# A change to a kernel

A Trainium2 kernel in Tile for eight cores. Each change is traced through the code before it is run; then its result is given, and at the end why.

## The inputs

From the reference program:

~~~python
D_MODEL = 2048
BATCH = 1
SEQ = 256
DEPTH = 1
PLE_DIM = 256
EPS = 1e-6
SSM_WIDTH = D_MODEL // 2
SSM_GROUP = 16
SSM_GROUPS = SSM_WIDTH // SSM_GROUP
SSM_STATE = 64
DT_MIN = 1e-3
DT_MAX = 1e-1
N_HEADS = 8
N_KV_HEADS = 2
HEAD_DIM = 128
ATTN_WIDTH = N_HEADS * HEAD_DIM
Q_LORA_RANK = 512
IDX_HEADS = 16
IDX_DIM = 64
TOPK_MAX = 256
Q_BLOCK = 128
IN_SIZES = (SSM_WIDTH, SSM_WIDTH, Q_LORA_RANK, N_KV_HEADS * HEAD_DIM, N_KV_HEADS * HEAD_DIM,
            ATTN_WIDTH, IDX_DIM, IDX_HEADS, D_MODEL, D_MODEL)
IN_WIDTH = sum(IN_SIZES)
kernel_name = "hybrid_s5_dsa_gated_block"
~~~

The reference program's inputs, by name, type and shape, before any split over the cores:

~~~text
x: bfloat16 [1, 256, 2048]
p: bfloat16 [1, 1, 256, 256]
g_mix: bfloat16 [1, 2048]
w_in: bfloat16 [1, 2048, 8272]
g_q: bfloat16 [1, 512]
w_uq: bfloat16 [1, 512, 1024]
w_uq_idx: bfloat16 [1, 512, 1024]
g_kidx: bfloat16 [1, 64]
a_re: bfloat16 [1, 64, 64]
a_im: bfloat16 [1, 64, 64]
log_dt: bfloat16 [1, 64]
b_re: bfloat16 [1, 64, 64, 16]
b_im: bfloat16 [1, 64, 64, 16]
c_re: bfloat16 [1, 64, 16, 64]
c_im: bfloat16 [1, 64, 16, 64]
d_skip: bfloat16 [1, 1024]
w_glu: bfloat16 [1, 1024, 2048]
w_ssm_out: bfloat16 [1, 1024, 2048]
w_attn_out: bfloat16 [1, 1024, 2048]
w_o: bfloat16 [1, 2048, 2048]
g_ple: bfloat16 [1, 2048]
w_ple_gate: bfloat16 [1, 2048, 2048]
w_ple: bfloat16 [1, 256, 2048]
g_ple_post: bfloat16 [1, 2048]
g_final: bfloat16 [2048]
~~~

## The kernel

This version passes the check below. Parts that the changes do not touch are left out, as marked.

~~~python
from concourse import mybir
import concourse.bass as bass
BF = mybir.dt.bfloat16
F32 = mybir.dt.float32
I32 = mybir.dt.int32
AF = mybir.ActivationFunctionType
OP = mybir.AluOpType
AX = mybir.AxisListType
ET = mybir.EngineType
EPS = 1e-6
MAGIC = 12582912.0
BIG = 1.0e30
MARK = -3.0e38
TWO_PI = 6.283185
RN = 2048.0 ** 0.5
G8 = [list(range(8))]
MESH = ("core_a", "core_b", "hbm")
def input_shard_spec():
    return {
        "x": (None, None, MESH),
        "a_re": (None, MESH, None),
        "a_im": (None, MESH, None),
        "log_dt": (None, MESH),
        "b_re": (None, MESH, None, None),
        "b_im": (None, MESH, None, None),
# ... lines 26 to 36 left out
    }
def kernel(tc, ins, outs):
    with tc.manual_schedule(engines={ET.PE, ET.Activation, ET.DVE, ET.Pool, ET.SP}):
        body(tc, ins, outs)
def body(tc, ins, outs):
    nc = tc.nc
    out = outs[0]
    V, S, P, T, Q = nc.vector, nc.scalar, nc.gpsimd, nc.tensor, nc.sync
    pid = nc.partition_id()
    group = {}
    def open_group(outs_, n):
        cm_ = tc.collective(replica_groups=G8, shared_outs=outs_, sems=n)
        cc = cm_.__enter__()
        group.update(cm=cm_, cc=cc, sems=list(cc.sems))
    def close_group():
        group["cm"].__exit__(None, None, None)
    def exchange(dst, src, **kw):
        cc, r = group["cc"], group["sems"].pop(0)
        inc = cc.remote_dma_broadcast_einops(dst, src, remote_sem=r, **kw)
        cc.wait_inc(r, inc, acquire=[dst])
    def allgather(dst, src):
        exchange(dst, src, repeat="R p f -> S p R f")
    def gate(dma, after):
        tc.add_manual_dep(dma.ins, after.ins.name,
                          mybir.DependencyInfo(mybir.DependencyClass.Sync, mybir.DependencyReason.DATA),
                          reason="dma order")
        return dma
    with tc.sbuf_pool(name="sb", bufs=1) as sb, tc.psum_pool(name="ps", bufs=6) as psp, \
            tc.psum_pool(name="pl", bufs=1) as psl:
        def ps(shape, dt=F32, name="ps"):
            return psp.tile(shape, dt, name=name, tag="ps")
        def sbt(shape, dt, name, tag=None):
            return sb.tile(shape, dt, name=name, tag=tag or name)
        winv = ins["w_in"][0].rearrange("(k p) n -> p k n", p=128)
        xs = sbt([128, 2, 256], BF, "xs")
        Q.dma_start(out=xs[:], in_=ins["x"][0].rearrange("(a p) f -> p a f", p=128))
        prg = sbt([16, 128], BF, "prg")
        ldt = sbt([4, 2], BF, "ldt")
        pra = sbt([8, 128], BF, "pra")
        S.dma_start(out=ldt[:], in_=ins["log_dt"][0].rearrange("(t g) -> t g", g=2))
        S.dma_start(out=prg[:], in_=ins["g_mix"][0].rearrange("(k p) -> k p", p=128))
        S.dma_start(out=pra[0:4, :], in_=ins["a_re"][0].rearrange("(t g) n -> t (g n)", g=2))
        S.dma_start(out=pra[4:8, :], in_=ins["a_im"][0].rearrange("(t g) n -> t (g n)", g=2))
        prq = sbt([4, 128], BF, "prq")
        S.dma_start(out=prq[:], in_=ins["g_q"][0].rearrange("(k p) -> k p", p=128))
        wq = sbt([128, 2, 8, 128], BF, "wq")
        wqv = ins["w_in"][0].rearrange("(r two p) n -> p two r n", two=2, p=128)
        for kk in range(2):
            for h in range(2):
                Q.dma_start(out=wq[:, kk, 4 * h:4 * h + 4, :], in_=wqv[:, kk, 4 * h:4 * h + 4, bass.ds(pid * 128 + 2048, 128)])
        crn = sbt([128, 2, 64], BF, "crn")
        Q.dma_start(out=crn[:, 0], in_=ins["c_re"][0].rearrange("g c n -> (g c) n"))
        Q.dma_start(out=crn[:, 1], in_=ins["c_im"][0].rearrange("g c n -> (g c) n"))
        brn = sbt([128, 2, 4, 16], BF, "brn")
        Q.dma_start(out=brn[:, 0], in_=ins["b_re"][0].rearrange("(t g) n c -> (g n) t c", g=2))
        Q.dma_start(out=brn[:, 1], in_=ins["b_im"][0].rearrange("(t g) n c -> (g n) t c", g=2))
        wk = sbt([128, 16, 80], BF, "wk")
        Q.dma_start(out=wk[:], in_=winv[:, :, 4096:4176])
        prb = sbt([8, 128], BF, "prb")
        V.memset(prb[:], 0.0)
        for g in range(2):
            Q.dma_start(out=prb[4:5, 64 * g:64 * g + 64], in_=ins["g_kidx"][0:1, :])
        Q.dma_start(out=prb[5:6, :], in_=ins["d_skip"][0:1, :])
        Q.dma_start(out=prb[6:8, :], in_=ins["g_ple"][0].rearrange("(k p) -> k p", p=128))
        wuqi = sbt([128, 4, 128], BF, "wuqi")
        Q.dma_start(out=wuqi[:], in_=ins["w_uq_idx"][0].rearrange("(k p) n -> p k n", p=128)[:, :, bass.ds(pid * 128, 128)])
        wuq = sbt([128, 4, 128], BF, "wuq")
        Q.dma_start(out=wuq[:], in_=ins["w_uq"][0].rearrange("(k p) n -> p k n", p=128)[:, :, bass.ds(pid * 128, 128)])
        xts = [sbt([128, 8, 256], BF, "xt0", "B"), sbt([128, 8, 256], BF, "xt1")]
        ssg = sbt([128, 8, 2], F32, "ssg")
        e1 = sbt([128, 8, 256], BF, "e1")
        e1l = sbt([128, 8, 256], BF, "e1l")
        kf = sbt([128, 8, 32], F32, "kf")
        e1q = sbt([128, 5, 8, 32], BF, "e1q")
        e2 = sbt([128, 8, 256], BF, "e2")
        ez = sbt([128, 8, 32], BF, "ez")
        e3a = sbt([128, 8, 256], BF, "e3a")
        e3b = sbt([128, 8, 8, 32], BF, "e3b")
        eag = sbt([128, 8, 2], F32, "eag")
        open_group([xts[0][:], xts[1][:], ssg[:], e1[:], e1l[:], kf[:], e1q[:], e2[:], ez[:], e3a[:], e3b[:]], 11)
        expo = sbt([128, 2], F32, "expo")
        V.memset(expo[:], -0.5)
        warm = sbt([128, 2], F32, "warm")
        S.activation(warm[:], expo[:], AF.Exp)
        onesf = sbt([128, 128], F32, "onesf")
        V.memset(onesf[:], 1.0)
        onesb = sbt([128, 512], BF, "onesb")
        idf = sbt([128, 128], F32, "idf")
        P.affine_select(out=idf[:], in_=onesf[:], pattern=[[-1, 128]], compare_op=OP.is_equal,
                        fill=0.0, base=0, channel_multiplier=1)
        V.memset(onesb[:], 1.0)
        idb = sbt([128, 128], BF, "idb")
        V.tensor_copy(idb[:], idf[:])
        jv = sbt([128, 5, 4], F32, "jv")
        P.iota(jv[:], pattern=[[1, 5], [0, 4]], base=0, channel_multiplier=0, allow_small_or_imprecise_dtypes=True)
        iot = sbt([128, 64], F32, "iot")
        P.iota(iot[:], pattern=[[4, 64]], base=0, channel_multiplier=0, allow_small_or_imprecise_dtypes=True)
        bd = sbt([128, 2, 4, 4, 2, 16], BF, "bd")
        kd = sbt([128, 3, 128], BF, "kd")
        sel4 = sbt([128, 32], F32, "sel4")
        P.tensor_add(sel4[:], idf[:, 0:32], idf[:, 32:64])
        P.tensor_add(sel4[:], sel4[:], idf[:, 64:96])
        P.tensor_add(sel4[:], sel4[:], idf[:, 96:128])
        nsel = sbt([32, 4, 32], BF, "nsel")
        P.tensor_scalar(nsel[:], idf[0:32, 0:32].unsqueeze(1).to_broadcast([32, 4, 32]), -BIG, None, OP.mult)
        m01 = sbt([32, 480], F32, "m01")
        V.memset(m01[:], 1.0)
        P.affine_select(out=m01[:], in_=m01[:], pattern=[[1, 480]], compare_op=OP.is_gt,
                        fill=0.0, base=-224, channel_multiplier=-1)
        nc01 = sbt([32, 256], F32, "nc01")
        P.tensor_copy(nc01[:], m01[:, bass.ds(224 - pid * 32, 256)])
        rep4 = sbt([128, 4, 32], F32, "rep4")
        P.tensor_copy(rep4[:], sel4[:].unsqueeze(1).to_broadcast([128, 4, 32]))
        V.memset(bd[:], 0.0)
        V.memset(kd[:], 0.0)
        par = sbt([128, 2], F32, "par")
        onec = sbt([128, 8], F32, "onec")
        V.tensor_reduce(onec[:].unsqueeze(2), idf[:].rearrange("p (a c) -> p a c", c=16), AX.X, OP.add)
        V.tensor_reduce(par[:].unsqueeze(2), onec[:].rearrange("p (t g) -> p g t", g=2), AX.X, OP.add)
        def junk(n):
            j_ps = ps([128, 512])
            for _ in range(n):
                T.matmul(j_ps[:], lhsT=onesb[:, 0:128], rhs=onesb[:], start=True, stop=True)
        def rsqrt_mean(dst, ssq, n, tmp):
            V.tensor_scalar(tmp, ssq, 1.0 / n, EPS, OP.mult, OP.add)
            P.tensor_tensor(dst, tmp, expo[:, 0:tmp.shape[1]], OP.pow)
        ssx = sbt([128, 2], F32, "ssx")
        sso = sbt([128, 2], F32, "sso")
        jk = sbt([128, 256], BF, "jk")
        ldr = sbt([4, 128], BF, "ldr")
        V.tensor_copy(ldr[:].rearrange("t (g n) -> t g n", g=2), ldt[:].unsqueeze(2).to_broadcast([4, 2, 64]))
        xsT = sbt([128, 2, 256], BF, "xsT")
        for kk in range(2):
            xt = ps([128, 256], BF)
            for a in range(2):
                T.transpose(xt[:, a * 128:(a + 1) * 128], xs[:, a, kk * 128:(kk + 1) * 128], idb[:])
            (V.tensor_copy if kk else S.copy)(xsT[:, kk, :], xt[:])
            allgather(xts[kk][:], xsT[:, kk, :])
        gm_ps = ps([128, 16], BF)
        T.transpose(gm_ps[:], prg[:], idb[0:16, 0:16])
        gmix = sbt([128, 16], F32, "gmix")
        gm2 = gmix[:].rearrange("p (r two) -> p two r", two=2)
        V.tensor_copy(gmix[:], gm_ps[:])
        pa_ps = ps([128, 16], BF)
        T.transpose(pa_ps[:, 0:8], pra[:], idb[0:8, 0:8])
        T.transpose(pa_ps[:, 8:12], ldr[:], idb[0:4, 0:4])
        T.transpose(pa_ps[:, 12:16], prq[:], idb[0:4, 0:4])
        gmc = sbt([128, 16], F32, "gmc")
        V.tensor_copy(gmc[:], pa_ps[:])
        junk(6)
        are, aim = gmc[:, 0:4], gmc[:, 4:8]
        dt_ = sbt([128, 4], F32, "dt_")
        t4 = sbt([128, 12, 4], F32, "t4")
        lamj = sbt([128, 5, 4], F32, "lamj")
        mg5 = sbt([128, 5, 4], F32, "mg5")
        lam, th, kk4, thr, fr, nr, den, ta, tb4, dr, di = (t4[:, i] for i in range(11))
        tu = sbt([128, 276], F32, "tu")
        tr = sbt([128, 276], F32, "tr")
        ag = sbt([128, 276], F32, "ag")
        xh = sbt([128, 16, 256], BF, "xh")
        wqs = sbt([128, 2, 2, 8, 128], BF, "wqs", "wga")
        sn = sbt([128, 2, 276], F32, "sn")
        gall = sbt([128, 8], F32, "gall")
        grole = sbt([128, 1], F32, "grole")
        kfs = sbt([128, 32], F32, "kfs")
        V.memset(gall[:], 1.0)
        V.memset(kfs[:], 0.0)
        V.tensor_copy(gall[:, 0:4], gmc[:, 12:16])
        V.tensor_copy(grole[:], gall[:, bass.ds(pid, 1)])
        for j in range(4):
            if j == 0:
                S.activation(dt_[:], gmc[:, 8:12], AF.Exp)
                P.tensor_mul(th, dt_[:], aim)
                P.tensor_mul(lam, dt_[:], are)
                P.tensor_scalar(kk4, th, 0.15915494309189535, MAGIC, OP.mult, OP.add)
                P.tensor_mul(lamj[:], jv[:], lam.unsqueeze(1).to_broadcast([128, 5, 4]))
                P.tensor_scalar(kk4, kk4, MAGIC, None, OP.subtract)
                P.tensor_mul(den, are, are)
                P.tensor_scalar(tb4, kk4, -6.28125, None, OP.mult)
# ... lines 216 to 222 left out
                P.tensor_scalar(fr, thr, 0.15915494309189535, None, OP.mult)
                P.tensor_mul(tu[:, 20:276].rearrange("p (t k) -> p t k", t=4), iot[:].unsqueeze(1).to_broadcast([128, 4, 64]),
                             fr.unsqueeze(2).to_broadcast([128, 4, 64]))
                P.tensor_mul(tu[:, 0:20].rearrange("p (j t) -> p j t", j=5), jv[:], fr.unsqueeze(1).to_broadcast([128, 5, 4]))
            for r_ in range(4 * (j % 2), 4 * (j % 2) + 4):
                gk = gm2[:, j // 2, r_:r_ + 1]
                if r_ % 4 == 3 and j < 3:
                    V.tensor_scalar(wqs[:, 0, j // 2, r_, :], wq[:, j // 2, r_, :], gk, None, OP.mult)
                else:
                    S.activation(wqs[:, 0, j // 2, r_, :], wq[:, j // 2, r_, :], AF.Copy, scale=gk)
            if j == 2:
                S.activation(mg5[:], lamj[:], AF.Exp)
            for r_ in range(4 * (j % 2), 4 * (j % 2) + 4):
                V.scalar_tensor_tensor(wqs[:, 1, j // 2, r_, :], wq[:, j // 2, r_, :], gm2[:, j // 2, r_:r_ + 1],
                                       wqs[:, 0, j // 2, r_, :], OP.mult, OP.subtract)
        for a in range(2):
            S.activation(jk[:], xs[:, a, :], AF.Square, accum_out=sso[:, a:a + 1])
        allgather(ssg[:], sso[:])
        q_ps = psl.tile([128, 256], F32, name="q_ps", tag="l")
        for kk in range(2):
            for r_ in range(8):
                for z in range(2):
                    T.matmul(q_ps[:], lhsT=wqs[:, z, kk, r_, :], rhs=xts[kk][:, r_, :],
                             start=(kk == 0 and r_ == 0 and z == 0), stop=(kk == 1 and r_ == 7 and z == 1))
        def xscale(eng, ks):
            for k in ks:
                if eng is S:
                    S.activation(xh[:, k, :], xts[k % 2][:, k // 2, :], AF.Copy, scale=gmix[:, k:k + 1])
                else:
                    V.tensor_scalar(xh[:, k, :], xts[k % 2][:, k // 2, :], gmix[:, k:k + 1], None, OP.mult)
        xof = sbt([128, 2, 8, 32], F32, "xof")
        xo = sbt([128, 2, 2, 8, 32], BF, "xo")
        rtmp = sbt([128, 2], F32, "rtmp")
        rst = sbt([128, 2], F32, "rst")
        def own(kk):
            V.tensor_mul(xof[:, kk], xts[kk][:, :, bass.ds(pid * 32, 32)], gm2[:, kk].unsqueeze(2).to_broadcast([128, 8, 32]))
        V.tensor_scalar(tr[:], tu[:], MAGIC, MAGIC, OP.add, OP.subtract)
        own(0)
        V.tensor_sub(ag[:], tr[:], tu[:])
        own(1)
        V.reciprocal(den, den)
        cd = sbt([128, 2, 2, 64], BF, "cd")
        for g in range(2):
            P.tensor_scalar(cd[:, :, g, :], crn[:], par[:, g:g + 1], None, OP.mult)
        S.activation(sn[:, 1, :], ag[:], AF.Sin, scale=0.5 * TWO_PI)
        S.activation(sn[:, 0, :], ag[:], AF.Sin, scale=-TWO_PI)
        P.tensor_mul(dr, are, den)
        P.tensor_mul(di, aim, den)
        S.copy(xo[:, 0], xof[:])
        e1qs = sbt([128, 5, 256], BF, "e1qs")
        e1s = sbt([128, 2, 256], BF, "e1s")
        V.tensor_scalar(e1s[:, 0, :], q_ps[:], grole[:], None, OP.mult)
        allgather(e1[:], e1s[:, 0, :])
        g_e1 = V.scalar_tensor_tensor(e1s[:, 1, :], q_ps[:], grole[:], e1s[:, 0, :], OP.mult, OP.subtract)
        allgather(e1l[:], e1s[:, 1, :])
        S.activation(e1qs[:, 4, :], q_ps[:], AF.Square)
        V.tensor_reduce(ssx[:].unsqueeze(2), ssg[:].rearrange("p r a -> p a r"), AX.X, OP.add)
        rsqrt_mean(rst[:], ssx[:], 2048.0, rtmp[:])
        magt = sbt([128, 4, 64], F32, "magt")
        P.tensor_copy(magt[:], mg5[:, 4, :].unsqueeze(2).to_broadcast([128, 4, 64]))
        P.memset(magt[:, :, 0:1], 0.0)
        V.tensor_sub(xo[:, 1], xof[:], xo[:, 0])
        xscale(V, (15, 14))
        dg = sbt([128, 2, 128], F32, "dg")
        for a in range(2):
            V.tensor_scalar(dg[:, a, :], idf[:], rst[:, a:a + 1], None, OP.mult)
        dgo = sbt([128, 4, 32], F32, "dgo")
        V.tensor_copy(dgo[:], dg[:].rearrange("p a t -> p (a t)")[:, bass.ds(pid * 32, 32)].unsqueeze(1).to_broadcast([128, 4, 32]))
        cT = sbt([128, 3, 4, 32], F32, "cT")
        cT_ps = ps([128, 2, 128], BF)
        for i in range(2):
            T.transpose(cT_ps[:, i, :], cd[:, i].rearrange("p g n -> p (g n)"), idb[:])
        S.copy(cT[:, 0].rearrange("p t c -> p (t c)"), cT_ps[:, 0, :])
        S.activation(cT[:, 1:3].rearrange("p i t c -> p (i t c)"), cT_ps[:].rearrange("p i c -> p (i c)"), AF.Copy, scale=-1.0)
        xscale(S, range(4))
        pb_ps = ps([128, 8], BF)
        T.transpose(pb_ps[:], prb[:], idb[0:8, 0:8])
        pc = sbt([128, 8], F32, "pc")
        k_ps = ps([32, 80])
        for z in range(2):
            if z:
                junk(2)
            for k in range(16):
                T.matmul(k_ps[:], lhsT=xo[:, z, k % 2, k // 2, :], rhs=wk[:, k, :], start=(k == 0 and z == 0), stop=(k == 15 and z == 1))
        ro_ps = ps([128, 1])
        T.matmul(ro_ps[:], lhsT=dgo[:].rearrange("p j r -> p (j r)"), rhs=onesf[:, 0:1], start=True, stop=True)
        qqs = []
        for w in (wuqi, wuq):
            qq = ps([128, 256])
            for k in range(4):
                T.matmul(qq[:], lhsT=w[:, k, :], rhs=e1[:, k, :], start=(k == 0), stop=False)
            qqs.append(qq)
        rb_ps = ps([128, 256])
        for a in range(2):
            T.matmul(rb_ps[:, a * 128:(a + 1) * 128], lhsT=onesf[:], rhs=dg[:, a, :], start=True, stop=True)
        for w, qq in zip((wuqi, wuq), qqs):
            for k in range(4):
                T.matmul(qq[:], lhsT=w[:, k, :], rhs=e1l[:, k, :], start=False, stop=(k == 3))
        cn = sbt([128, 276], F32, "cn")
        pw = sbt([128, 2, 5, 4], F32, "pw")
        kr = sbt([32, 144], F32, "kr")
        ksc = sbt([32, 4], F32, "ksc")
        qrs = sbt([128, 4], F32, "qrs")
        V.scalar_tensor_tensor(cn[:], sn[:, 1, :], -2.0, sn[:, 1, :], OP.mult, OP.mult)
        V.tensor_mul(pw[:, 1], mg5[:], sn[:, 0, 0:20].rearrange("p (j t) -> p j t", j=5))
        V.tensor_copy(qrs[:, 0:1], ro_ps[:])
        V.scalar_tensor_tensor(pw[:, 0], cn[:, 0:20].rearrange("p (j t) -> p j t", j=5), 1.0, mg5[:], OP.add, OP.mult)
        V.tensor_mul(qrs[:, 1:2], qrs[:, 0:1], qrs[:, 0:1])
        S.activation(jk[0:32, 0:64], k_ps[:, 0:64], AF.Square, accum_out=ksc[:, 0:1])
        S.copy(kr[:, 64:144], k_ps[:])
        S.copy(kr[:, 0:64], k_ps[:, 0:64])
        V.tensor_copy(pc[:], pb_ps[:])
        V.scalar_tensor_tensor(ksc[:, 2:3], ksc[:, 0:1], 1.0 / 64.0, qrs[0:32, 1:2], OP.mult, OP.mult)
        V.tensor_scalar(nr, pw[:, 0, 1, :], 1.0, None, OP.subtract)
        V.tensor_scalar(ksc[:, 2:3], ksc[:, 2:3], EPS, None, OP.add)
        fre = sbt([128, 2, 4], F32, "fre")
        ai_ = pw[:, 1, 1, :]
        V.tensor_mul(ta, ai_, dr)
        V.tensor_mul(tb4, nr, di)
# ... lines 342 to 347 left out
        rbc = sbt([128, 256], F32, "rbc")
        S.copy(rbc[:], rb_ps[:])
        tab = sbt([128, 2, 4, 64], BF, "tab")
        S.copy(tab[:, 1], sn[:, 0, 20:276].rearrange("p (t k) -> p t k", t=4))
        S.activation(tab[:, 0], cn[:, 20:276].rearrange("p (t k) -> p t k", t=4), AF.Copy, bias=1.0)
        dd = sbt([128, 128], BF, "dd")
        V.tensor_scalar(dd[:], idb[:], pc[:, 5:6], None, OP.mult)
        cm = sbt([128, 4, 4, 4, 32], F32, "cm", "D")
        cv = sbt([128, 2, 4, 4, 32], BF, "cv")
        def pwb(i, w):
            return pw[:, i, 0:4, :].unsqueeze(3).to_broadcast([128, 4, 4, w])
        def ctb(i):
            return cT[:, i].unsqueeze(1).to_broadcast([128, 4, 4, 32])
        P.tensor_tensor(ksc[:, 3:4], ksc[:, 2:3], expo[0:32, 0:1], OP.pow)
        P.tensor_mul(cm[:, 0], pwb(0, 32), ctb(0))
        xscale(S, (4,))
        f0 = fre[:, 0].unsqueeze(2).to_broadcast([128, 4, 16])
        f1 = fre[:, 1].unsqueeze(2).to_broadcast([128, 4, 16])
        bb = sbt([128, 2, 4, 16], F32, "bb")
        bt = sbt([128, 2, 4, 16], F32, "bt")
        kdg = sbt([32, 32], F32, "kdg")
        bm = sbt([128, 4, 4, 4, 16], F32, "bm")
        def bbb(i):
            return bb[:, i].unsqueeze(1).to_broadcast([128, 4, 4, 16])
        V.tensor_mul(bt[:, 0], brn[:, 1], f1)
        V.tensor_mul(bt[:, 1], brn[:, 0], f1)
        V.tensor_scalar(kdg[:], idf[0:32, 0:32], ksc[:, 3:4], qrs[0:32, 0:1], OP.mult, OP.mult)
        V.tensor_mul(bb[:, 0], brn[:, 0], f0)
        V.tensor_mul(bb[:, 1], brn[:, 1], f0)
# ... lines 377 to 379 left out
        T.matmul(wi_ps[:], lhsT=kr[:, 128:144], rhs=kdg[:], start=True, stop=True)
        V.tensor_sub(bb[:, 0], bb[:, 0], bt[:, 0])
        V.tensor_add(bb[:, 1], bb[:, 1], bt[:, 1])
        xscale(V, (11, 10))
        V.tensor_scalar(kfs[:], kn_ps[:], pc[:, 4:5], None, OP.mult)
        allgather(kf[:], kfs[:])
        wu = sbt([128, 16, 128], BF, "wu")
        gate(Q.dma_start(out=wu[:], in_=winv[:, :, bass.ds(pid * 128, 128)]), g_e1)
        for n in range(2):
            S.copy(e1qs[:, 2 * n, :], qqs[n][:])
            g_q = V.tensor_sub(e1qs[:, 2 * n + 1, :], qqs[n][:], e1qs[:, 2 * n, :])
        exchange(e1q[:], e1qs[:], rearrange="R p x (S r) -> S p x R r")
        xscale(S, range(5, 10))
        wi = sbt([16, 32], F32, "wi")
        V.tensor_copy(wi[:], wi_ps[:])
        V.tensor_mul(bm[:, 2], pwb(0, 16), bbb(1))
        V.tensor_mul(bm[:, 3], pwb(1, 16), bbb(0))
        kf2 = kf[:].rearrange("p r t -> p (r t)")
        kx = sbt([128, 2, 256], BF, "kx")
        junk(4)
        wsel_ps = ps([128, 4])
        for j in range(4):
            rhs = idf[0:16, 0:16].rearrange("p (b j a) -> p j a b", b=2, j=4)[:, j]
            T.matmul(wsel_ps[32 * j:32 * j + 32, :].rearrange("p (a b) -> p a b", a=2), lhsT=wi[:], rhs=rhs, start=True, stop=True)
        wsel = sbt([128, 4], F32, "wsel")
        V.tensor_copy(wsel[:], wsel_ps[:])
        wred = sbt([128, 4, 32], F32, "wred")
        V.tensor_mul(wred[:], sel4[:].unsqueeze(1).to_broadcast([128, 4, 32]), wsel[:].unsqueeze(2).to_broadcast([128, 4, 32]))
        u_ps = psl.tile([128, 256], F32, name="u_ps", tag="y")
        for k in range(10):
            T.matmul(u_ps[:], lhsT=wu[:, k, :], rhs=xh[:, k, :], start=(k == 0), stop=False)
        V.tensor_mul(bm[:, 0], pwb(0, 16), bbb(0))
        V.tensor_mul(bm[:, 1], pwb(1, 16), bbb(1))
        S.copy(kx[:, 0, :], kf2)
        V.tensor_sub(kx[:, 1, :], kf2, kx[:, 0, :])
        for g in range(2):
            lo, hi = 64 * g, 64 * g + 64
            P.tensor_add(bd[lo:hi, 1, :, :, g, :], bm[lo:hi, 2], bm[lo:hi, 3])
            V.tensor_sub(bd[lo:hi, 0, :, :, g, :], bm[lo:hi, 0], bm[lo:hi, 1])
        P.tensor_mul(cm[:, 1], pwb(1, 32), ctb(2))
        P.tensor_add(cv[:, 0], cm[:, 0], cm[:, 1])
        rel = sbt([128, 4, 256], F32, "rel")
        for a in range(2):
            r_ps = ps([128, 2, 256])
            lo, hi = 64 * a, 64 * a + 64
            for b in range(2):
                for n, (qa, ka) in enumerate([(0, 0), (1, 0), (0, 1)]):
                    T.matmul(r_ps[:, b, :], lhsT=e1q[lo:hi, qa, 4 * b:4 * b + 4, :].rearrange("p h r -> p (h r)"),
                             rhs=kx[lo:hi, ka, :], start=(n == 0), stop=(n == 2), tile_position=(lo, 0))
            S.activation(rel[:, 2 * a:2 * a + 2, :], r_ps[:], AF.Relu)
        css = sbt([128, 2], F32, "css")
        lsc = sbt([128, 1], F32, "lsc")
        for k in range(10, 16):
            T.matmul(u_ps[:], lhsT=wu[:, k, :], rhs=xh[:, k, :], start=False, stop=(k == 15))
        c1_ps = ps([128, 1])
        T.matmul(c1_ps[:], lhsT=e1q[:, 4, 0:4, :].rearrange("p k r -> p (k r)"), rhs=onesb[:, 0:1], start=True, stop=True)
        S.copy(css[:, 0:1], c1_ps[:])
        ub = sbt([128, 256], BF, "ub")
        bu = sbt([128, 2, 4, 64], BF, "bu")
# ... lines 439 to 441 left out
        for i in range(2):
            bT_ps = ps([128, 4, 128], BF)
            for j in range(4):
                T.transpose(bT_ps[:, j, :], bd[:, i, j].rearrange("p t g c -> p (t g c)"), idb[:])
            V.tensor_copy(bT[:, i], bT_ps[:])
        sc_ps = ps([32, 256])
        for m in range(1):
            T.matmul(sc_ps[:], lhsT=wred[:, m, :], rhs=rel[:, m, :], start=(m == 0), stop=False)
        for t in range(4):
            b_ps = ps([128, 2, 64])
            for i in range(2):
                for j in range(4):
                    T.matmul(b_ps[:, i, :], lhsT=bT[32 * t:32 * t + 32, i, 3 - j, :], rhs=u4[32 * t:32 * t + 32, j, :],
                             start=(j == 0), stop=(j == 3), tile_position=(32 * t, 0))
            S.copy(bu[:, :, t, :], b_ps[:])
        P.tensor_mul(cm[:, 2], pwb(1, 32), ctb(1))
        P.tensor_mul(cm[:, 3], pwb(0, 32), ctb(2))
# ... lines 459 to 461 left out
        c2_ps = ps([128, 1])
        T.matmul(c2_ps[:], lhsT=rep4[:].rearrange("p j r -> p (j r)"), rhs=css[:, 0:1], start=True, stop=True)
        S.activation(css[:, 1:2], c2_ps[:], AF.Copy, scale=1.0 / 512.0)
        P.tensor_mul(qrs[:, 1:2], css[:, 1:2], qrs[:, 1:2])
        P.tensor_scalar(qrs[:, 1:2], qrs[:, 1:2], EPS, None, OP.add)
        P.tensor_tensor(qrs[:, 2:3], qrs[:, 1:2], expo[:, 0:1], OP.pow)
        P.tensor_mul(lsc[:], qrs[:, 2:3], qrs[:, 0:1])
        P.tensor_scalar(lsc[:], lsc[:], 128.0 ** -0.5, None, OP.mult)
        kt_ps = ps([128, 3, 32])
        for tau in range(3):
            for t in range(4):
                for i in range(2):
                    T.matmul(kt_ps[32 * t:32 * t + 32, tau, :], lhsT=bd[:, i, tau, t].rearrange("p g c -> p (g c)"),
                             rhs=cv[:, i, 0, t, :], start=(i == 0), stop=(i == 1), tile_position=(0, 32 * t))
        for t in range(4):
            S.copy(kd[32 * t:32 * t + 32, :, 32 * t:32 * t + 32], kt_ps[32 * t:32 * t + 32])
        kc = sbt([128, 2, 256], F32, "kc")
        kh = sbt([128, 2, 2, 256], BF, "kh")
        P.tensor_add(kc[:], e1[:, 4:6, :], e1l[:, 4:6, :])
        P.tensor_mul(kc[:], kc[:], rbc[:].unsqueeze(1).to_broadcast([128, 2, 256]))
        hg = sbt([128, 2], F32, "hg")
        xg = sbt([128, 2, 256], F32, "xg", "rel")
        wza = sbt([128, 16, 128], BF, "wza")
        wzs = sbt([128, 16, 128], BF, "wzs")
        gate(Q.dma_start(out=wza[:], in_=winv[:, :, bass.ds(pid * 128 + 3072, 128)]), g_q)
        Q.dma_start(out=wzs[:], in_=winv[:, :, bass.ds(pid * 128 + 1024, 128)])
        wgs = sbt([128, 16, 256], BF, "wgs")
        Q.dma_start(out=wgs[:], in_=winv[:, :, bass.ds(pid * 256 + 4176, 256)])
        wglu = sbt([128, 8, 2, 128], BF, "wglu")
        gluv = ins["w_glu"][0].rearrange("(k p) n -> p k n", p=128)
        for i in range(2):
            Q.dma_start(out=wglu[:, :, i, :], in_=gluv[:, :, bass.ds(pid * 128 + 1024 * i, 128)])
        pr = sbt([128, 2, 256], BF, "pr")
        Q.dma_start(out=pr[:], in_=ins["p"][0, 0].rearrange("(a p) f -> p a f", p=128))
        wple = sbt([128, 2, 256], BF, "wple")
        Q.dma_start(out=wple[:], in_=ins["w_ple"][0].rearrange("(k p) n -> p k n", p=128))
        grow = sbt([1, 2, 256], BF, "grow")
        Q.dma_start(out=grow[:, 0, :], in_=ins["g_ple_post"][0:1, :])
        Q.dma_start(out=grow[:, 1, :], in_=ins["g_final"].rearrange("(o f) -> o f", o=1))
        wga = sbt([128, 16, 256], BF, "wga")
        wso = sbt([128, 8, 256], BF, "wso", "bm")
        wao = sbt([128, 8, 256], BF, "wao", "wu")
        wo = sbt([128, 16, 256], BF, "wo", "D")
        Q.dma_start(out=wga[:], in_=winv[:, :, bass.ds(pid * 256 + 6224, 256)])
        S.activation(warm[:], expo[:], AF.Tanh)
        rt = sbt([128, 4, 4, 64], BF, "rt")
# ... lines 508 to 516 left out
        wrk = sbt([32, 256], F32, "wrk")
        V.scalar_tensor_tensor(wrk[:], nc01[:], -BIG, sc_ps[:], OP.mult, OP.add)
        def proj(w, c0, kr=range(16), pp_=None):
            pp_ = pp_ or ps([128, 256])
            for k in kr:
                T.matmul(pp_[:], lhsT=w[:, k, c0:c0 + 128], rhs=xh[:, k, :], start=(k == 0), stop=(k == 15))
            return pp_
        wov = ins["w_o"][0].rearrange("(k p) n -> p k n", p=128)
        za = sbt([128, 256], F32, "za")
        zat = sbt([128, 256], F32, "zat")
# ... lines 527 to 540 left out
        y_ps = psl.tile([128, 256], F32, name="y_ps", tag="l")
        def y_out():
            yv4 = y_ps[:].rearrange("p (k i) -> p i k", i=4)
            for r in range(4):
                m = (r + 1) % 4
                T.matmul(yv4[:, r, :], lhsT=dd[:], rhs=u4[:, r, :], start=True, stop=False, skip_group_check=True)
                if r < 3:
                    for tau in range(r + 1):
                        T.matmul(yv4[:, r, :], lhsT=kd[:, tau, :], rhs=u4[:, r - tau, :], start=False, stop=False, skip_group_check=True)
                for t in range(4):
                    for i in range(2):
                        o_ = yv4[32 * t:32 * t + 32, r, 1:64] if r < 3 else yv4[32 * t:32 * t + 32, r, :]
                        rh = hh[:, i, t, 0:63] if r < 3 else hh[:, i, t, :]
                        T.matmul(o_, lhsT=cv[:, i, m, t, :], rhs=rh, start=False, stop=(i == 1),
                                 tile_position=(0, 32 * t), skip_group_check=True)
        def v_out():
            for g in range(2):
                v_ps = ps([128, 2, 128], BF)
                for kb in range(2):
                    T.transpose(v_ps[:, kb, :], e1[:, 6 + g, kb * 128:(kb + 1) * 128], idb[:])
                for kb in range(2):
                    S.activation(vt[:, g, kb, :], v_ps[:, kb, :], AF.Copy, scale=rst[:, kb:kb + 1])
        def ple():
            pT_ps = ps([128, 2, 256], BF)
            for k in range(2):
                for a in range(2):
                    T.transpose(pT_ps[:, k, a * 128:(a + 1) * 128], pr[:, a, k * 128:(k + 1) * 128], idb[:])
            S.copy(ppT[:], pT_ps[:])
            gp_ps = ps([128, 512])
            T.matmul(gp_ps[:], lhsT=onesb[0:1, 0:128], rhs=grow[:].rearrange("o a f -> o (a f)"), start=True, stop=True)
            S.activation(gbc[:], gp_ps[:, 0:256], AF.Copy, scale=RN / 2)
            S.activation(gfb[:], gp_ps[:, 256:512], AF.Copy, scale=RN)
        def ple_e():
            for a in range(2):
                e_ps = ps([128, 256])
                for k in range(2):
                    T.matmul(e_ps[:], lhsT=ppT[:, k, a * 128:(a + 1) * 128], rhs=wple[:, k, :], start=(k == 0), stop=(k == 1))
                S.activation(jk[:], e_ps[:], AF.Square, accum_out=esq[:, a:a + 1])
                S.copy(ef[:, a, :], e_ps[:])
        def scan(i):
            V.tensor_tensor_scan(sc[:, i].rearrange("p t f -> p (t f)"), magt[:].rearrange("p t f -> p (t f)"),
                                 vr[:, i].rearrange("p t f -> p (t f)"), 0.0, OP.mult, OP.add)
        def scan_b():
            V.tensor_mul(rt[:, 0], tab[:, 0], sc[:, 0])
            V.tensor_mul(rt[:, 2], tab[:, 1], sc[:, 0])
            V.tensor_mul(rt[:, 1], tab[:, 1], sc[:, 1])
            V.tensor_mul(rt[:, 3], tab[:, 0], sc[:, 1])
            V.tensor_sub(hh[:, 0], rt[:, 0], rt[:, 1])
            V.tensor_add(hh[:, 1], rt[:, 2], rt[:, 3])
        def top0():
            scan(0)
            scan(1)
            zp["za"] = proj(wza, 0)
            S.copy(za[:], zp["za"][:])
            P.tensor_mul(za[:], za[:], rbc[:])
            S.activation(zat[:], za[:], AF.Tanh, scale=0.5)
        def top1():
            scan_b()
            v_out()
            zp["zs"] = proj(wzs, 0)
            y_out()
            S.activation(y2[:], y_ps[:], AF.Square)
        def top2():
            V.scalar_tensor_tensor(zab[:], zat[:], 1.0, za[:], OP.add, OP.mult)
            exchange(ez[:], zab[:], rearrange="R p (S r) -> S p R r")
            S.copy(kh[:, 0], kc[:])
            P.tensor_sub(kh[:, 1], kc[:], kh[:, 0])
            zp["g0"] = proj(wgs, 0)
        def top3():
            pass
        def top4():
            V.scalar_tensor_tensor(y2[:], y2[:], 1.0 / 0.044715, y_ps[:], OP.add, OP.mult)
            S.activation(y2[:], y2[:], AF.Tanh, scale=0.044715 * 0.7978845608028654)
            S.copy(zs[:], zp["zs"][:])
        def top5():
            g_y = V.scalar_tensor_tensor(yb[:], y2[:], 1.0, y_ps[:], OP.add, OP.mult)
            allgather(e2[:], yb[:])
            P.tensor_mul(zs[:], zs[:], rbc[:])
            P.tensor_scalar(hg[:], pc[:, 6:8], RN / 4, None, OP.mult)
            for i in range(2):
                P.tensor_scalar(xg[:, i, :], xsT[:, i, :], pc[:, 6 + i:7 + i], RN / 2, OP.mult, OP.mult)
            S.activation(zst[:], zs[:], AF.Tanh, scale=0.5)
            zp["g1"] = proj(wgs, 128)
            gate(Q.dma_start(out=wso[:], in_=ins["w_ssm_out"][0].rearrange("(k p) n -> p k n", p=128)), g_y)
            Q.dma_start(out=wao[:], in_=ins["w_attn_out"][0].rearrange("(k p) n -> p k n", p=128))
            Q.dma_start(out=wo[:, 0:8, :], in_=wov[:, 0:8, :])
        def top6():
            pass
        def top7():
            V.scalar_tensor_tensor(zs[:], zst[:], 1.0, zs[:], OP.add, OP.mult)
        fill = [top0, top1, top2, top3, top4, top5, top6, top7]
# ... lines 632 to 690 left out
        gate(Q.dma_start(out=wo[:, 8:16, :], in_=wov[:, 8:16, :]), g_o)
# ... lines 692 to 698 left out
        gate(Q.dma_start(out=wpg[:, 0:8, :], in_=wpgv[:, 0:8, :]), g_z)
# ... lines 700 to 724 left out
        def ssum(dst, parts):
            V.tensor_scalar(t8[:, 0:8] if len(parts.shape) < 3 else t8[:].rearrange("p (r h) -> p r h", h=2), parts, 1.0, 2048.0 * EPS, OP.mult, OP.add, accum_out=dst)
        def rsq(dst, tmp, parts):
            ssum(tmp, parts)
            P.tensor_tensor(dst, tmp, expo[:, 0:1], OP.pow)
# ... lines 730 to 756 left out
        def stat(a):
            st = ps([128, 1])
            for i in range(2):
                T.matmul(st[:], lhsT=sq[:, a, i, :], rhs=onesb[:, 0:1], start=(i == 0), stop=(i == 1))
            S.copy(x2s[:, a:a + 1], st[:])
            allgather(xag[:, a], x2s[:, a:a + 1])
        def xrow(a):
            xr_ps = ps([128, 256])
            for i in range(2):
                T.transpose(xr_ps[:, i * 128:(i + 1) * 128], x2T[:, a, i, :], idf[:])
            S.copy(x2r[:, a, :], xr_ps[:])
        gate(Q.dma_start(out=wpg[:, 8:16, :], in_=wpgv[:, 8:16, :]), g_m)
# ... lines 769 to 784 left out
        def pgate(a, h, kr):
            for k in kr:
                T.matmul(g_pss[a][h][:], lhsT=e5[:, a, k // 2, k % 2, :], rhs=wpg[:, k, hs[h]], start=(k == 0), stop=(k == 15))
        def tanh(a, h):
            S.activation(gt[:, a, hs[h]], g_pss[a][h][:], AF.Tanh, scale=xs2[:, a, 1:2])
        def fin(a, hh_):
            for h in hh_:
                V.tensor_mul(gt[:, a, hs[h]], gt[:, a, hs[h]], efb[:, a, hs[h]])
            for h in hh_:
                V.tensor_add(gt[:, a, hs[h]], gt[:, a, hs[h]], efx[:, a, hs[h]])
            for h in hh_:
                V.tensor_mul(e6s[:, a, 64 * h:64 * h + 64].bitcast(BF), gt[:, a, hs[h]], gfb[:, hs[h]])
        def sqs(a):
            for h in range(2):
                S.activation(jk[:, hs[h]], gt[:, a, hs[h]], AF.Square, accum_out=e6s[:, a, 128 + h:129 + h].bitcast(F32))
            allgather(e6[:, a], e6s[:, a])
# ... lines 801 to 829 left out
~~~

## The check

Each version is built for the chip and then run in the instruction-level simulator with its race detector on. The run must end, and the outputs must be finite and agree with the reference within bounds. A version can fail by a data race, a semaphore race, a deadlock, NaN or inf, wrong values, a read of memory that it has not written, or a refusal by the build. The simulator fills memory that was never written with NaN and refuses most reads of bytes that still belong to an earlier tile. Tile gives a tile its slot at its first write; tiles of one tag take their slots in the order in which the code first writes them, while other ready work may be reordered; a deadlock over slots is found when the kernel is built. The race detector takes semaphore waits and drains, with what follows from them, as order. Queue order serves between TensorE's matmuls and transposes, except in the row-tile case below; on another engine it does not order a compute instruction's write after an earlier compute instruction's read, whatever the distance. It also counts as data races, when nothing orders them, two engines on one PSUM bank and 32-partition quadrant, reads included; two matmuls from different row tiles of one tiling mode into one bank and quadrant; and two Pool instructions in which different Q7 cores both read or both write the same 16 partitions, the cores being counted from each operand's start partition. A wait on an engine's compute instruction covers its earlier compute instructions. Most reads of SBUF or PSUM bytes last written under another tensor's name are refused, padding included.

## Change 1, to the kernel above

~~~diff
--- before.py
+++ after.py
@@ -69,31 +69,28 @@
             return sb.tile(shape, dt, name=name, tag=tag or name)
         winv = ins["w_in"][0].rearrange("(k p) n -> p k n", p=128)
         xs = sbt([128, 2, 256], BF, "xs")
-        Q.dma_start(out=xs[:], in_=ins["x"][0].rearrange("(a p) f -> p a f", p=128))
+        S.dma_start(out=xs[:], in_=ins["x"][0].rearrange("(a p) f -> p a f", p=128))
         prg = sbt([16, 128], BF, "prg")
         ldt = sbt([4, 2], BF, "ldt")
         pra = sbt([8, 128], BF, "pra")
-        S.dma_start(out=ldt[:], in_=ins["log_dt"][0].rearrange("(t g) -> t g", g=2))
         S.dma_start(out=prg[:], in_=ins["g_mix"][0].rearrange("(k p) -> k p", p=128))
-        S.dma_start(out=pra[0:4, :], in_=ins["a_re"][0].rearrange("(t g) n -> t (g n)", g=2))
-        S.dma_start(out=pra[4:8, :], in_=ins["a_im"][0].rearrange("(t g) n -> t (g n)", g=2))
         prq = sbt([4, 128], BF, "prq")
-        S.dma_start(out=prq[:], in_=ins["g_q"][0].rearrange("(k p) -> k p", p=128))
         wq = sbt([128, 2, 8, 128], BF, "wq")
         wqv = ins["w_in"][0].rearrange("(r two p) n -> p two r n", two=2, p=128)
         for kk in range(2):
             for h in range(2):
                 Q.dma_start(out=wq[:, kk, 4 * h:4 * h + 4, :], in_=wqv[:, kk, 4 * h:4 * h + 4, bass.ds(pid * 128 + 2048, 128)])
+        Q.dma_start(out=ldt[:], in_=ins["log_dt"][0].rearrange("(t g) -> t g", g=2))
+        Q.dma_start(out=pra[0:4, :], in_=ins["a_re"][0].rearrange("(t g) n -> t (g n)", g=2))
+        Q.dma_start(out=pra[4:8, :], in_=ins["a_im"][0].rearrange("(t g) n -> t (g n)", g=2))
+        Q.dma_start(out=prq[:], in_=ins["g_q"][0].rearrange("(k p) -> k p", p=128))
         crn = sbt([128, 2, 64], BF, "crn")
         Q.dma_start(out=crn[:, 0], in_=ins["c_re"][0].rearrange("g c n -> (g c) n"))
         Q.dma_start(out=crn[:, 1], in_=ins["c_im"][0].rearrange("g c n -> (g c) n"))
         brn = sbt([128, 2, 4, 16], BF, "brn")
         Q.dma_start(out=brn[:, 0], in_=ins["b_re"][0].rearrange("(t g) n c -> (g n) t c", g=2))
         Q.dma_start(out=brn[:, 1], in_=ins["b_im"][0].rearrange("(t g) n c -> (g n) t c", g=2))
-        wk = sbt([128, 16, 80], BF, "wk")
-        Q.dma_start(out=wk[:], in_=winv[:, :, 4096:4176])
         prb = sbt([8, 128], BF, "prb")
-        V.memset(prb[:], 0.0)
         for g in range(2):
             Q.dma_start(out=prb[4:5, 64 * g:64 * g + 64], in_=ins["g_kidx"][0:1, :])
         Q.dma_start(out=prb[5:6, :], in_=ins["d_skip"][0:1, :])
@@ -102,6 +99,13 @@
         Q.dma_start(out=wuqi[:], in_=ins["w_uq_idx"][0].rearrange("(k p) n -> p k n", p=128)[:, :, bass.ds(pid * 128, 128)])
         wuq = sbt([128, 4, 128], BF, "wuq")
         Q.dma_start(out=wuq[:], in_=ins["w_uq"][0].rearrange("(k p) n -> p k n", p=128)[:, :, bass.ds(pid * 128, 128)])
+        wu = sbt([128, 16, 128], BF, "wu")
+        wuv = winv[:, :, bass.ds(pid * 128, 128)]
+        Q.dma_start(out=wu[:, 0:6, :], in_=wuv[:, 0:6, :])
+        wk = sbt([128, 2, 80], BF, "wk")
+        wkv = ins["w_in"][0][bass.ds(pid * 256, 256), 4096:4176].rearrange("(k p) n -> p k n", p=128)
+        kpr = sbt([128, 8, 32], F32, "kpr")
+        kps = sbt([128, 256], F32, "kps")
         xts = [sbt([128, 8, 256], BF, "xt0", "B"), sbt([128, 8, 256], BF, "xt1")]
         ssg = sbt([128, 8, 2], F32, "ssg")
         e1 = sbt([128, 8, 256], BF, "e1")
@@ -113,7 +117,10 @@
         e3a = sbt([128, 8, 256], BF, "e3a")
         e3b = sbt([128, 8, 8, 32], BF, "e3b")
         eag = sbt([128, 8, 2], F32, "eag")
-        open_group([xts[0][:], xts[1][:], ssg[:], e1[:], e1l[:], kf[:], e1q[:], e2[:], ez[:], e3a[:], e3b[:]], 11)
+        open_group([xts[0][:], xts[1][:], ssg[:], kpr[:], e1[:], e1l[:], kf[:], e1q[:], e2[:], ez[:], e3a[:], e3b[:]], 12)
+        gall = sbt([128, 8], F32, "gall")
+        grole = sbt([128, 1], F32, "grole")
+        kfs = sbt([128, 32], F32, "kfs")
         expo = sbt([128, 2], F32, "expo")
         V.memset(expo[:], -0.5)
         warm = sbt([128, 2], F32, "warm")
@@ -125,6 +132,10 @@
         P.affine_select(out=idf[:], in_=onesf[:], pattern=[[-1, 128]], compare_op=OP.is_equal,
                         fill=0.0, base=0, channel_multiplier=1)
         V.memset(onesb[:], 1.0)
+        V.memset(prb[:], 0.0)
+        V.memset(kps[:], 0.0)
+        V.memset(kfs[:], 0.0)
+        V.memset(gall[:], 1.0)
         idb = sbt([128, 128], BF, "idb")
         V.tensor_copy(idb[:], idf[:])
         jv = sbt([128, 5, 4], F32, "jv")
@@ -140,19 +151,6 @@
         nsel = sbt([32, 4, 32], BF, "nsel")
         P.tensor_scalar(nsel[:], idf[0:32, 0:32].unsqueeze(1).to_broadcast([32, 4, 32]), -BIG, None, OP.mult)
         m01 = sbt([32, 480], F32, "m01")
-        V.memset(m01[:], 1.0)
-        P.affine_select(out=m01[:], in_=m01[:], pattern=[[1, 480]], compare_op=OP.is_gt,
-                        fill=0.0, base=-224, channel_multiplier=-1)
-        nc01 = sbt([32, 256], F32, "nc01")
-        P.tensor_copy(nc01[:], m01[:, bass.ds(224 - pid * 32, 256)])
-        rep4 = sbt([128, 4, 32], F32, "rep4")
-        P.tensor_copy(rep4[:], sel4[:].unsqueeze(1).to_broadcast([128, 4, 32]))
-        V.memset(bd[:], 0.0)
-        V.memset(kd[:], 0.0)
-        par = sbt([128, 2], F32, "par")
-        onec = sbt([128, 8], F32, "onec")
-        V.tensor_reduce(onec[:].unsqueeze(2), idf[:].rearrange("p (a c) -> p a c", c=16), AX.X, OP.add)
-        V.tensor_reduce(par[:].unsqueeze(2), onec[:].rearrange("p (t g) -> p g t", g=2), AX.X, OP.add)
         def junk(n):
             j_ps = ps([128, 512])
             for _ in range(n):
@@ -164,26 +162,42 @@
         sso = sbt([128, 2], F32, "sso")
         jk = sbt([128, 256], BF, "jk")
         ldr = sbt([4, 128], BF, "ldr")
-        V.tensor_copy(ldr[:].rearrange("t (g n) -> t g n", g=2), ldt[:].unsqueeze(2).to_broadcast([4, 2, 64]))
         xsT = sbt([128, 2, 256], BF, "xsT")
+        xtp = []
         for kk in range(2):
             xt = ps([128, 256], BF)
             for a in range(2):
                 T.transpose(xt[:, a * 128:(a + 1) * 128], xs[:, a, kk * 128:(kk + 1) * 128], idb[:])
-            (V.tensor_copy if kk else S.copy)(xsT[:, kk, :], xt[:])
-            allgather(xts[kk][:], xsT[:, kk, :])
+            xtp.append(xt)
         gm_ps = ps([128, 16], BF)
         T.transpose(gm_ps[:], prg[:], idb[0:16, 0:16])
+        g_x0 = V.tensor_copy(xsT[:, 0, :], xtp[0][:])
+        allgather(xts[0][:], xsT[:, 0, :])
+        gate(Q.dma_start(out=wk[:], in_=wkv), g_x0)
         gmix = sbt([128, 16], F32, "gmix")
         gm2 = gmix[:].rearrange("p (r two) -> p two r", two=2)
         V.tensor_copy(gmix[:], gm_ps[:])
+        V.memset(m01[:], 1.0)
+        V.memset(kd[:], 0.0)
+        V.tensor_copy(xsT[:, 1, :], xtp[1][:])
+        allgather(xts[1][:], xsT[:, 1, :])
+        P.affine_select(out=m01[:], in_=m01[:], pattern=[[1, 480]], compare_op=OP.is_gt,
+                        fill=0.0, base=-224, channel_multiplier=-1)
+        nc01 = sbt([32, 256], F32, "nc01")
+        P.tensor_copy(nc01[:], m01[:, bass.ds(224 - pid * 32, 256)])
+        rep4 = sbt([128, 4, 32], F32, "rep4")
+        P.tensor_copy(rep4[:], sel4[:].unsqueeze(1).to_broadcast([128, 4, 32]))
+        junk(6)
         pa_ps = ps([128, 16], BF)
-        T.transpose(pa_ps[:, 0:8], pra[:], idb[0:8, 0:8])
-        T.transpose(pa_ps[:, 8:12], ldr[:], idb[0:4, 0:4])
-        T.transpose(pa_ps[:, 12:16], prq[:], idb[0:4, 0:4])
         gmc = sbt([128, 16], F32, "gmc")
-        V.tensor_copy(gmc[:], pa_ps[:])
-        junk(6)
+        def small():
+            V.tensor_copy(ldr[:].rearrange("t (g n) -> t g n", g=2), ldt[:].unsqueeze(2).to_broadcast([4, 2, 64]))
+            T.transpose(pa_ps[:, 0:8], pra[:], idb[0:8, 0:8])
+            T.transpose(pa_ps[:, 8:12], ldr[:], idb[0:4, 0:4])
+            T.transpose(pa_ps[:, 12:16], prq[:], idb[0:4, 0:4])
+            V.tensor_copy(gmc[:], pa_ps[:])
+            V.tensor_copy(gall[:, 0:4], gmc[:, 12:16])
+            V.tensor_copy(grole[:], gall[:, bass.ds(pid, 1)])
         are, aim = gmc[:, 0:4], gmc[:, 4:8]
         dt_ = sbt([128, 4], F32, "dt_")
         t4 = sbt([128, 12, 4], F32, "t4")
@@ -196,15 +210,9 @@
         xh = sbt([128, 16, 256], BF, "xh")
         wqs = sbt([128, 2, 2, 8, 128], BF, "wqs", "wga")
         sn = sbt([128, 2, 276], F32, "sn")
-        gall = sbt([128, 8], F32, "gall")
-        grole = sbt([128, 1], F32, "grole")
-        kfs = sbt([128, 32], F32, "kfs")
-        V.memset(gall[:], 1.0)
-        V.memset(kfs[:], 0.0)
-        V.tensor_copy(gall[:, 0:4], gmc[:, 12:16])
-        V.tensor_copy(grole[:], gall[:, bass.ds(pid, 1)])
         for j in range(4):
-            if j == 0:
+            if j == 1:
+                small()
                 S.activation(dt_[:], gmc[:, 8:12], AF.Exp)
                 P.tensor_mul(th, dt_[:], aim)
                 P.tensor_mul(lam, dt_[:], are)
@@ -230,11 +238,22 @@
                     V.tensor_scalar(wqs[:, 0, j // 2, r_, :], wq[:, j // 2, r_, :], gk, None, OP.mult)
                 else:
                     S.activation(wqs[:, 0, j // 2, r_, :], wq[:, j // 2, r_, :], AF.Copy, scale=gk)
-            if j == 2:
-                S.activation(mg5[:], lamj[:], AF.Exp)
             for r_ in range(4 * (j % 2), 4 * (j % 2) + 4):
                 V.scalar_tensor_tensor(wqs[:, 1, j // 2, r_, :], wq[:, j // 2, r_, :], gm2[:, j // 2, r_:r_ + 1],
                                        wqs[:, 0, j // 2, r_, :], OP.mult, OP.subtract)
+        S.activation(mg5[:], lamj[:], AF.Exp)
+        gown = sbt([128, 2], F32, "gown")
+        wks = sbt([128, 2, 2, 80], BF, "wks")
+        V.tensor_copy(gown[:], gmix[:, bass.ds(pid * 2, 2)])
+        for kk in range(2):
+            V.tensor_scalar(wks[:, 0, kk, :], wk[:, kk, :], gown[:, kk:kk + 1], None, OP.mult)
+        for kk in range(2):
+            V.scalar_tensor_tensor(wks[:, 1, kk, :], wk[:, kk, :], gown[:, kk:kk + 1], wks[:, 0, kk, :], OP.mult, OP.subtract)
+        par = sbt([128, 2], F32, "par")
+        onec = sbt([128, 8], F32, "onec")
+        V.tensor_reduce(onec[:].unsqueeze(2), idf[:].rearrange("p (a c) -> p a c", c=16), AX.X, OP.add)
+        V.tensor_reduce(par[:].unsqueeze(2), onec[:].rearrange("p (t g) -> p g t", g=2), AX.X, OP.add)
+        V.memset(bd[:], 0.0)
         for a in range(2):
             S.activation(jk[:], xs[:, a, :], AF.Square, accum_out=sso[:, a:a + 1])
         allgather(ssg[:], sso[:])
@@ -244,22 +263,20 @@
                 for z in range(2):
                     T.matmul(q_ps[:], lhsT=wqs[:, z, kk, r_, :], rhs=xts[kk][:, r_, :],
                              start=(kk == 0 and r_ == 0 and z == 0), stop=(kk == 1 and r_ == 7 and z == 1))
+        kp_ps = ps([80, 256])
+        for z in range(2):
+            for kk in range(2):
+                T.matmul(kp_ps[:], lhsT=wks[:, z, kk, :], rhs=xsT[:, kk, :], start=(z == 0 and kk == 0), stop=(z == 1 and kk == 1))
         def xscale(eng, ks):
             for k in ks:
                 if eng is S:
                     S.activation(xh[:, k, :], xts[k % 2][:, k // 2, :], AF.Copy, scale=gmix[:, k:k + 1])
                 else:
                     V.tensor_scalar(xh[:, k, :], xts[k % 2][:, k // 2, :], gmix[:, k:k + 1], None, OP.mult)
-        xof = sbt([128, 2, 8, 32], F32, "xof")
-        xo = sbt([128, 2, 2, 8, 32], BF, "xo")
         rtmp = sbt([128, 2], F32, "rtmp")
         rst = sbt([128, 2], F32, "rst")
-        def own(kk):
-            V.tensor_mul(xof[:, kk], xts[kk][:, :, bass.ds(pid * 32, 32)], gm2[:, kk].unsqueeze(2).to_broadcast([128, 8, 32]))
         V.tensor_scalar(tr[:], tu[:], MAGIC, MAGIC, OP.add, OP.subtract)
-        own(0)
         V.tensor_sub(ag[:], tr[:], tu[:])
-        own(1)
         V.reciprocal(den, den)
         cd = sbt([128, 2, 2, 64], BF, "cd")
         for g in range(2):
@@ -268,11 +285,12 @@
         S.activation(sn[:, 0, :], ag[:], AF.Sin, scale=-TWO_PI)
         P.tensor_mul(dr, are, den)
         P.tensor_mul(di, aim, den)
-        S.copy(xo[:, 0], xof[:])
         e1qs = sbt([128, 5, 256], BF, "e1qs")
         e1s = sbt([128, 2, 256], BF, "e1s")
         V.tensor_scalar(e1s[:, 0, :], q_ps[:], grole[:], None, OP.mult)
         allgather(e1[:], e1s[:, 0, :])
+        S.copy(kps[0:80, :], kp_ps[:])
+        exchange(kpr[:], kps[:], rearrange="R p (S r) -> S p R r")
         g_e1 = V.scalar_tensor_tensor(e1s[:, 1, :], q_ps[:], grole[:], e1s[:, 0, :], OP.mult, OP.subtract)
         allgather(e1l[:], e1s[:, 1, :])
         S.activation(e1qs[:, 4, :], q_ps[:], AF.Square)
@@ -281,7 +299,6 @@
         magt = sbt([128, 4, 64], F32, "magt")
         P.tensor_copy(magt[:], mg5[:, 4, :].unsqueeze(2).to_broadcast([128, 4, 64]))
         P.memset(magt[:, :, 0:1], 0.0)
-        V.tensor_sub(xo[:, 1], xof[:], xo[:, 0])
         xscale(V, (15, 14))
         dg = sbt([128, 2, 128], F32, "dg")
         for a in range(2):
@@ -298,12 +315,6 @@
         pb_ps = ps([128, 8], BF)
         T.transpose(pb_ps[:], prb[:], idb[0:8, 0:8])
         pc = sbt([128, 8], F32, "pc")
-        k_ps = ps([32, 80])
-        for z in range(2):
-            if z:
-                junk(2)
-            for k in range(16):
-                T.matmul(k_ps[:], lhsT=xo[:, z, k % 2, k // 2, :], rhs=wk[:, k, :], start=(k == 0 and z == 0), stop=(k == 15 and z == 1))
         ro_ps = ps([128, 1])
         T.matmul(ro_ps[:], lhsT=dgo[:].rearrange("p j r -> p (j r)"), rhs=onesf[:, 0:1], start=True, stop=True)
         qqs = []
@@ -312,6 +323,9 @@
             for k in range(4):
                 T.matmul(qq[:], lhsT=w[:, k, :], rhs=e1[:, k, :], start=(k == 0), stop=False)
             qqs.append(qq)
+        k_ps = ps([32, 80])
+        kT = sbt([128, 32], F32, "kT")
+        T.transpose(k_ps[:], kT[0:80, :], idf[0:80, 0:80])
         rb_ps = ps([128, 256])
         for a in range(2):
             T.matmul(rb_ps[:, a * 128:(a + 1) * 128], lhsT=onesf[:], rhs=dg[:, a, :], start=True, stop=True)
@@ -328,6 +342,7 @@
         V.tensor_copy(qrs[:, 0:1], ro_ps[:])
         V.scalar_tensor_tensor(pw[:, 0], cn[:, 0:20].rearrange("p (j t) -> p j t", j=5), 1.0, mg5[:], OP.add, OP.mult)
         V.tensor_mul(qrs[:, 1:2], qrs[:, 0:1], qrs[:, 0:1])
+        V.tensor_reduce(kT[:].unsqueeze(2), kpr[:].rearrange("p R r -> p r R"), AX.X, OP.add)
         S.activation(jk[0:32, 0:64], k_ps[:, 0:64], AF.Square, accum_out=ksc[:, 0:1])
         S.copy(kr[:, 64:144], k_ps[:])
         S.copy(kr[:, 0:64], k_ps[:, 0:64])
@@ -383,8 +398,7 @@
         xscale(V, (11, 10))
         V.tensor_scalar(kfs[:], kn_ps[:], pc[:, 4:5], None, OP.mult)
         allgather(kf[:], kfs[:])
-        wu = sbt([128, 16, 128], BF, "wu")
-        gate(Q.dma_start(out=wu[:], in_=winv[:, :, bass.ds(pid * 128, 128)]), g_e1)
+        gate(Q.dma_start(out=wu[:, 6:16, :], in_=wuv[:, 6:16, :]), g_e1)
         for n in range(2):
             S.copy(e1qs[:, 2 * n, :], qqs[n][:])
             g_q = V.tensor_sub(e1qs[:, 2 * n + 1, :], qqs[n][:], e1qs[:, 2 * n, :])
~~~

### Trace

1. The hunks in order.
- Loads: `xs` moves from Q to S; `ldt`, `pra` and `prq` move from S to Q, behind `wq`; the early full `wk` load and the early `V.memset(prb[:], 0.0)` go.
- `wu` is declared early with `wu[:, 0:6, :]` loaded on Q; `wk` shrinks to [128, 2, 80]; `kpr` and `kps` are new.
- The group gains `kpr[:]`, and its semaphore count goes from 11 to 12. `gall`, `grole`, `kfs` are declared earlier.
- Memsets of `prb`, `kps`, `kfs`, `gall` are placed after that of `onesb`.
- `m01`, `nc01`, `rep4`, `kd`, `bd`, `par`, `onec` move later.
- Transposes of `xs` collect in `xtp`; both copies to `xsT` are now on V; `wk` is loaded gated on `g_x0`; `small()` gathers the parameter transposes and is called at j == 1.
- `mg5` moves after the j loop; `gown` and `wks` are new.
- `kp_ps` [80, 256] accumulates four matmuls; `xof`, `xo` and `own` go.
- `kps` is copied and exchanged into `kpr`.
- The old 32-matmul `k_ps` loop goes; a transpose of `kT` fills `k_ps`; a V reduce writes `kT`.
- The later `wu` load covers only blocks 6 to 15.

2. Loads. Does `xs` on S reach its reader in order? Both transposes of `xs` are traced after its DMA, so Tile makes the dependency. `ldt`, `pra` and `prq` are read only inside `small()`, later in the code than their Q loads. `ldr` is written in `small()` before its transpose. Engine changes alone cost nothing here.

3. `prb`. The lines now run `prb[4:5, 64 * g:64 * g + 64]` by DMA, `prb[5:6, :]` by DMA, `prb[6:8, :]` by DMA, and only afterwards `V.memset(prb[:], 0.0)`. Is the memset harmless because it concerns only rows 0 to 3? Its operand is `prb[:]`, all 8 rows. Dependencies follow code order, so the memset is a write after those four DMA writes and waits for them. After it every row is zero. `T.transpose(pb_ps[:], prb[:], idb[0:8, 0:8])` then gives zeros and `V.tensor_copy(pc[:], pb_ps[:])` makes `pc` all zero. Before the change the memset stood first and the DMAs filled rows 4 to 7.
Consequences: `kfs = kn_ps * pc[:, 4:5]` is zero, so all indexer scores are zero before the mask; `dd = idb * pc[:, 5:6]` is zero, so the skip term vanishes; `hg` and `xg`, scaled by `pc[:, 6:8]`, are zero. These are finite but wrong numbers. No printed line reloads `prb`.

4. `wu`. Blocks 0 to 5 by the early Q DMA, blocks 6 to 15 by the gated DMA, disjoint and together 16. `u_ps` reads blocks 0 to 9 after both in code. The first write of `wu` precedes that of `wao`, the other tile of tag `wu`, which is written in `top5`, after the last matmul on `wu`. Order of the tag holds.

5. The group. Does 12 match the exchanges? One extra call, `exchange(kpr[:], ...)`, pops one extra semaphore, and the old count was exact or larger, so popping is covered. All cores run the same code, so position in the list agrees. The source `kps` is [128, 256], split as S = 8, r = 32, into `kpr` [128, 8, 32]: shapes match. Rows 80 to 127 of `kps` are zeroed by `V.memset(kps[:], 0.0)`, and rows 0 to 79 are filled by `S.copy(kps[0:80, :], kp_ps[:])`, so the whole source is written.

6. Partial products. With pid = 0 the `wk` rows are 0 to 255, pid = 3 rows 768 to 1023, pid = 7 rows 1792 to 2047. `gown` takes `gmix` columns 2·pid and 2·pid + 1, that is k = 2·pid + kk, matching `xsT[:, kk, :]`, the core's own 256 columns. `wks[:, 0]` is the rounded product and `wks[:, 1]` the remainder, both written for kk 0 and 1 before the matmuls. z, kk = (0,0) starts and (1,1) stops, one group of 256 fp32 columns, 1 KiB, in one bank. M = 80 touches three quadrants, and S reads it after the last matmul. Operands are bf16 on both sides. Summing over R then gives the full contraction.

7. The reduction. The PE line is `T.transpose(k_ps[:], kT[0:80, :], idf[0:80, 0:80])`, directly after `kT = sbt([128, 32], F32, "kT")`. Who wrote `kT` by then? Searching the printed code: the only write is `V.tensor_reduce(kT[:].unsqueeze(2), kpr[:].rearrange("p R r -> p r R"), AX.X, OP.add)`, which stands after the `rb_ps` matmuls, the second half of the `qq` matmuls, and several V lines. `sbt` uses tag `kT`, which nothing else printed uses, so no earlier tile wrote it either.
Could the schedule place the reduce first, since it is on another engine? Dependencies are recorded as instructions are traced: at the transpose there is no earlier write of `kT`, so no read-after-write wait can exist. The later reduce is a write after that read and must wait for the transpose. The order is thus fixed the wrong way round. `kT` gets its slot only at its first write, so the transpose reads a tile with no written bytes, and at best bytes filled with NaN.
`k_ps` would then carry those into `ksc` and `kr`.

8. Correction to the weight of step 3: the zeroed `prb` needs a complete run to show, while the `kT` read is met at the transpose, well before `pc` is used in `kfs`.

9. PSUM slots. Order of `ps` tiles in this stretch: `kp_ps`, `cT_ps`, `pb_ps`, `ro_ps`, `qq`, `qq`, `k_ps`, `rb_ps`. With six buffers `k_ps` can take the slot of `kp_ps`, freed by the S copy into `kps`, and `rb_ps` that of `cT_ps`, whose S copies stand earlier. `pa_ps` is first written in `small()`, after `junk(6)`. The `xtp` pair and `gm_ps` are read by V early. No cycle appears.

10. Moved constants. `gall` is memset to 1 before `small()` fills columns 0 to 3, then `grole` reads it. `kfs` is zeroed before its later write. `m01` is memset on V before the Pool select. `par` precedes `cd`; `bd` and `kd` are zeroed before their fills. `lamj` is written at j == 1 before `mg5` after the loop. `tu` is written at j == 1, before `tr`. Space shrinks: `xof`, `xo` and most of `wk` outweigh the additions.

11. Weighing. Two faults are certain on every schedule: `kT` read before its only write, and `prb` cleared after its loads. The first is met first, at the transpose into `k_ps`, whether at the tracing of a tile without a slot or at the read itself. The forecast is a read of never-written memory; wrong values from `pc` would follow otherwise.

Verdict before the run: it reads memory that it has not written, or goes out of bounds (chance of passing: 2 in 100).

### Result

The version produced NaN or inf.

~~~text
concourse.bass_interp.WorkerFailure: Worker process crashed during simulation: 3 (exit code 1), 5 (exit code 1), 6 (exit code 1), 7 (exit code 1)
Worker 3 raised bass_rust.NonfiniteError: ps_417 has 2048 nan elements, 100%
(The other workers' errors are in this exception's `raised`, and on stderr.)
~~~

## Trying a fix

Step 7 found this fault. The 2048 elements of ps_417, 100% NaN, match `k_ps[:, 0:64]`, 32 by 64, read by the `AF.Square` activation. The `kT` reduce must precede its transpose. Step 3's `prb` memset, which this stop hides, must precede the DMAs.

~~~diff
--- before.py
+++ after.py
@@ -92,4 +92,5 @@
         Q.dma_start(out=brn[:, 1], in_=ins["b_im"][0].rearrange("(t g) n c -> (g n) t c", g=2))
         prb = sbt([8, 128], BF, "prb")
+        V.memset(prb[:], 0.0)
         for g in range(2):
             Q.dma_start(out=prb[4:5, 64 * g:64 * g + 64], in_=ins["g_kidx"][0:1, :])
@@ -133,5 +134,4 @@
                         fill=0.0, base=0, channel_multiplier=1)
         V.memset(onesb[:], 1.0)
-        V.memset(prb[:], 0.0)
         V.memset(kps[:], 0.0)
         V.memset(kfs[:], 0.0)
@@ -326,4 +326,5 @@
         k_ps = ps([32, 80])
         kT = sbt([128, 32], F32, "kT")
+        V.tensor_reduce(kT[:].unsqueeze(2), kpr[:].rearrange("p R r -> p r R"), AX.X, OP.add)
         T.transpose(k_ps[:], kT[0:80, :], idf[0:80, 0:80])
         rb_ps = ps([128, 256])
@@ -343,5 +344,4 @@
         V.scalar_tensor_tensor(pw[:, 0], cn[:, 0:20].rearrange("p (j t) -> p j t", j=5), 1.0, mg5[:], OP.add, OP.mult)
         V.tensor_mul(qrs[:, 1:2], qrs[:, 0:1], qrs[:, 0:1])
-        V.tensor_reduce(kT[:].unsqueeze(2), kpr[:].rearrange("p R r -> p r R"), AX.X, OP.add)
         S.activation(jk[0:32, 0:64], k_ps[:, 0:64], AF.Square, accum_out=ksc[:, 0:1])
         S.copy(kr[:, 64:144], k_ps[:])
~~~

The reduce now writes `kT` from the received `kpr` before the transpose reads it, and `prb` keeps its loaded rows. The new wait of PE on V closes no cycle: the reduce needs only the exchange, fed by `kp_ps` and the S copy. Tiles and semaphores stay as they were, with twelve exchanges likely. What remains is a fault in left-out lines or a numeric bound that the stop hid. Chance of passing: 85 in 100.

The patched version passed the check.

The run confirms that with both mends the values agree with the reference; the patched version was not run on a chip. The patch cures the early `kT` read. It gives up an overlap: the V lines for `cn` and `pw` now queue behind the arrival of `kpr`, and the `prb` memset's move is taken back. The `prb` hunk was not run alone, so its need is not proven by a run. "twelve exchanges likely" guesses at left-out lines.

## Why change 1 failed

The code decides it by a rule of tracing: of the writes to its bytes, a reader waits for those traced before it, not for later ones, and a write traced later waits for the reader. Before the change `k_ps` came from matmuls on `xo` and `wk`, both written earlier in the code.

The same rule gives the second fault. A memset of `prb[:]` traced after the loads follows them and clears them; before the change it stood first.

On a chip the harm is real by the code's own order (not run): the transpose would take whatever bytes lay there, and the keys in `kr` and their scale in `ksc` would be built from them, finite or not.

The trace in hindsight. Step 7 decided it: it found the single write of `kT` after its read, fixed that order, and saw NaN passing into `k_ps`. The run settles that the build did not refuse the early read.

Step 2 is false: "Both transposes of `xs`" should be four, two values of `kk` times two of `a`. Step 11 is likely false in "at the transpose into `k_ps`": the named tile is in PSUM, and its element count fits the later read of `k_ps[:, 0:64]`. Step 8 makes the same claim in "met at the transpose" and is likely false there too.

Step 3's second fault holds by the code, but its wrong values are not what stopped this run. Step 5's old semaphore count partly rested on left-out lines.

To carry over. When a change adds a tile or moves a write, check that every read's bytes are written by lines that stand before it in the code: a later write is ordered behind that read instead of feeding it. Check likewise that a moved memset still stands before the loads into the bytes that it covers.
